# A change to a kernel

A Trainium2 kernel in raw Bass. Each change is traced through the code before it is run; then its result is given, and at the end why.

## The inputs

From the reference program:

~~~python
D_MODEL = 1024
BATCH = 1
SEQ = 256
DEPTH = 2
N_MIXERS = 3
BLOCK = 128
NORM_EPS = 1e-6
SB_HEADS = 16
SB_HEAD_DIM = 64
SB_WIDTH = SB_HEADS * SB_HEAD_DIM
MLA_HEADS = 8
MLA_NOPE_DIM = 128
MLA_ROPE_DIM = 64
MLA_QK_DIM = MLA_NOPE_DIM + MLA_ROPE_DIM
MLA_V_DIM = 128
MLA_Q_RANK = 256
MLA_KV_RANK = 128
MLA_WIDTH = MLA_HEADS * MLA_V_DIM
ROPE_THETA = 10000.0
SWA_HEADS = 16
SWA_KV_HEADS = 4
SWA_GROUP = SWA_HEADS // SWA_KV_HEADS
SWA_HEAD_DIM = 64
SWA_WINDOW = 128
SWA_WIDTH = SWA_HEADS * SWA_HEAD_DIM
DEPTH_2 = 1
GRID_W = 64
CTX_LEN = 256
N_MOD = 6
EPS = 1e-6
NEG_INF = -1e30
D_MIX = D_MODEL
NA_HEAD_DIM = 64
D_NA = D_MIX // 2
NA_HEADS = D_NA // NA_HEAD_DIM
NA_WIN_H = 8
NA_WIN_W = 16
RPB_H = 2 * NA_WIN_H - 1
RPB_W = 2 * NA_WIN_W - 1
D_HY = D_MIX // 4
HY_ORDER = 2
HY_SHORT = 3
HY_EMB = 33
HY_FILT = 64
HY_FAST_DECAY = 0.3
HY_SLOW_DECAY = 1.5
HY_TARGET = 1e-2
D_CF = D_MIX - D_NA - D_HY
CF_KERNEL = 31
D_IN = 3 * D_NA + (HY_ORDER + 1) * D_HY + 2 * D_CF
def setup_inputs(seed=0):
    out = dict(first_inputs(seed))
    for name, value in second_inputs(seed + 1).items():
        if name != "x":
            out[name + "_2"] = value
    return out
def setup_inputs(seed=0):
    import zlib
    import numpy as np
    out = dict(_drawn_inputs(seed))
    spreads = {}
    factors = {'l0_norm': 4.179,
     'l1_norm': 8.0,
     'l1_q_a_norm': 8.0,
     'l1_kv_a_norm': 8.0,
     'l1_q_head_norm': 8.0,
     'l1_k_head_norm': 8.0,
     'ctx_2': 2.844,
     'b_mod_2': 4.706,
     'norm1_g_2': 8.0,
     'norm2_g_2': 28.059,
     'na_rpb_2': 64.0,
     'hy_short_b_2': 21.529,
     'hy_filt_b1_2': 8.0,
     'hy_filt_freq_2': 8.0,
     'hy_filt_b2_2': 8.0,
     'cf_dw_b_2': 64.0,
     'cf_ln_g_2': 200.0,
     'cf_ln_b_2': 200.0,
     'final_norm_g_2': 25.26,
     'cf_dw_w_2': 3.109}
    for name, (base, spread) in spreads.items():
        noise = np.random.default_rng([zlib.crc32(name.encode()), seed]).standard_normal(out[name].shape)
        drawn = base * np.exp(spread * noise) if base else spread * noise
        out[name] = jnp.asarray(drawn.astype(out[name].dtype))
    for name, factor in factors.items():
        out[name] = (out[name] * factor).astype(out[name].dtype)
    return out
~~~

## The kernel

This version passes the check below. Parts that the changes do not touch are left out, as marked.

~~~python
import math
from collections import deque
from contextlib import ExitStack
import numpy as np
# ... lines 5 to 10 stand in the diff
T = 256
D = 1024
NEG = -1e30
NSLOT = 6
SLOT = 4096
TWO_PI = 2.0 * math.pi
MAGIC = 1.5 * 2.0 ** 23
COLS = {}
def _cols_layout():
    at = 0
# ... lines 21 to 27 left out
CONST = {}
def _const_layout():
    at = 0
# ... lines 31 to 36 left out
NCONST = _const_layout()
# ... lines 38 to 44 left out
    def activation(self, *a, **k):
        return lambda e: e.activation(*a, **k)
    def tensor_scalar(self, *a, **k):
        return lambda e: e.tensor_scalar(*a, **k)
    def tensor_tensor(self, *a, **k):
        return lambda e: e.tensor_tensor(*a, **k)
    def scalar_tensor_tensor(self, *a, **k):
        return lambda e: e.scalar_tensor_tensor(*a, **k)
    def tensor_copy(self, *a, **k):
        return lambda e: e.tensor_copy(*a, **k)
# ... lines 55 to 73 left out
class Queue:
    def __init__(self, name, sem):
        self.name, self.sem, self.n, self.items, self.seen = name, sem, 0, [], {}
    def waits(self, after):
        need = {}
        for tok in after:
            if tok is None:
                continue
            s, v = tok
            if self.seen.get(id(s), 0) < v:
                need[id(s)] = (s, max(v, need.get(id(s), (s, 0))[1]))
        for k, (s, v) in need.items():
            self.seen[k] = v
            self.items.append(("w", s, v))
    def __call__(self, fn, *after):
        self.waits(after)
        self.n += 1
        self.items.append(("i", fn(REC), self.sem, 1))
        return (self.sem, self.n)
    def dma(self, fn, sem, *after):
        self.waits(after)
        self.items.append(("i", fn(REC), sem, 16))
    def more(self, fn):
        self.items.append(("m", fn(REC)))
class Buf:
    def __init__(self, ap):
        self.ap, self.free = ap, ()
def build_program(nc, ins, outs, level=99):
# ... lines 102 to 109 stand in the diff
    act = Queue("act", sem("s_act"))
    dve = Queue("dve", sem("s_dve"))
# ... lines 112 to 126 stand in the diff
    BB = late[1][:, 10 * T:18 * T]
    R = late[2][:, NCONST:NCONST + 11 * T]
    at = CONST["fwd"][0]
    ring += [late[1][:, 0:SLOT], late[2][:, at:at + SLOT], late[0][:, 0:SLOT]]
    b16 = ctx.enter_context(nc.sbuf_tensor("b16", [128, 256], mybir.dt.bfloat16))
# ... lines 132 to 137 left out
    banks = [Buf(ctx.enter_context(nc.psum_tensor(f"ps{i}", [128, 512], F32))) for i in range(8)]
    turn = [0]
    rota = [5]
    def bank():
        b = banks[turn[0] % rota[0]]
        turn[0] += 1
        return b
    def c_(name, a=None, b=None):
        at, n = CONST[name]
        return CC[:, at + (a or 0):at + (n if b is None else b)]
    def p_(name, i=0, n=1):
        at, _ = COLS[name]
        return PC[:, at + i:at + i + n]
    def v3(t, c, w=T, at=0):
        return t[:, at:at + c * w].rearrange("p (c t) -> p c t", c=c)
    s_ld = {}
    def load(q, name, dst, src, *after):
        s = sem("s_ld_" + name)
# ... lines 156 to 162 left out
    def mark(name):
        MARKS.append((name, CNT[0], CNT[1]))
    slot_sem = [sem(f"s_ring{i}") for i in range(NSLOT + 3)]
    slot_uses = [0] * (NSLOT + 3)
    slot_free = [()] * (NSLOT + 3)
# ... lines 168 to 180 stand in the diff
    def rsq(ap, *k):
        act.items.append(("t", "sqrt_and_others"))
# ... lines 183 to 195 stand in the diff
        k1 = dve(lambda e: e.tensor_scalar(sm_r, b.ap[:, 0:T], -1.0 / dim, eps, ALU.mult, ALU.add), k, *smr_free[0])
        b.free = (k1,)
        k2 = rsq(sm_r, k1)
        ko = []
        for c in range(nch):
# ... lines 201 to 205 left out
        smr_free[0] = (k3,) if bias_of is None else (ko[-1], (dve.sem, dve.n))
# ... lines 207 to 210 left out
    def proj_T(W, kW, hsrc, kh, cols, nch, consume):
        for j0 in range(0, len(cols), 2):
            b = bank()
            js = cols[j0:j0 + 2]
            for n, j in enumerate(js):
                for c in range(nch):
                    first = n == 0 and c == 0
                    if c < nch - 1:
                        pe.waits([kW, kh[c]] + (list(b.free) if first else []))
                        pe.more(lambda e, n=n, j=j, c=c: mm(
                            e, b.ap[:, n * T:(n + 1) * T], W[:, c, j:j + 128], hsrc(c), c == 0, False))
                    else:
                        k = pe(lambda e, n=n, j=j, c=c: mm(
                            e, b.ap[:, n * T:(n + 1) * T], W[:, c, j:j + 128], hsrc(c), c == 0, True), kW, kh[c],
                            *(b.free if first else ()))
            b.free = consume(j0, b, k)
        return k
    def proj_tok(W, kW, hsrc, kh, t, a, n, nch, consume, order=None):
        b = bank()
        for c in range(nch):
            f = lambda e, c=c: mm(e, b.ap[:, 0:n], hsrc(c)[:, t * 128:(t + 1) * 128], W[:, c, a:a + n], c == 0, c == nch - 1)
            if c < nch - 1:
                pe.waits([kW, kh[c]] + (list(b.free) if c == 0 else []))
                pe.more(f)
            else:
                k = pe(f, kW, kh[c], *(b.free if c == 0 else ()))
        b.free = consume(b, k)
        return k
    fillers = []
    def fill(n=1):
# ... lines 241 to 260 stand in the diff
                    c = half * 4 + j0 + n
                    xc = xT[:, c * T:(c + 1) * T]
                    if scale_of is None:
                        kk = dve(lambda e, n=n, xc=xc: e.tensor_tensor(xc, b.ap[:, n * T:(n + 1) * T], xc, ALU.add), k, *k_extra)
                    else:
                        kk = dve(lambda e, n=n, xc=xc, c=c: e.scalar_tensor_tensor(
# ... lines 267 to 285 stand in the diff
    s2 = sil3[:, :, 0:2]
    cview = PC[:, COLS["c"][0]:COLS["c"][0] + 16].rearrange("p (c t) -> p c t", c=8)
    k_c0 = dve(lambda e: e.memset(sil[:, :], 0.0))
    k_c = act(lambda e: e.activation(s2, cview, ACT.Tanh, scale=0.5), k_pc, k_c0)
    k_c = dve(lambda e: e.scalar_tensor_tensor(s2, s2, 1.0, cview, ALU.add, ALU.mult), k_c)
# ... lines 291 to 293 left out
    def mod_piece(g, i):
        b = banks[5]
        def run():
            W, kW, slot = piece(I["w_mod_2"][0].rearrange("(c p) n -> p c n", p=128)[:, 2 * i:2 * i + 2, g * 2048:(g + 1) * 2048], 2, 2048)
            pe.waits([k_c, kW, *b.free])
# ... lines 299 to 307 left out
            if i == 3:
                k1 = act(lambda e: e.activation(mtmp.ap, b.ap[:, :], ACT.Copy), k, *mtmp.free, *k_spec)
# ... lines 310 to 312 left out
                src = b.ap[:, :].rearrange("p (j q r) -> p q j r", j=4, q=4)[:, :, :, 0:2]
                dst = mod[:, 32 * g:32 * g + 32].rearrange("p (q j r) -> p q j r", q=4, j=4)
# ... lines 315 to 323 left out
    def m_(group, c, ctx_=0):
        j = (group * 8 + c) * 2 + ctx_
        return mod[:, j:j + 1]
    def hyena_filters():
# ... lines 328 to 338 left out
        kk = BB[0:64, 1280:1536]
# ... lines 340 to 365 left out
        ks = []
        for t in range(2):
            bf, bb = bank(), bank()
            k1 = pe(lambda e: mm(e, bf.ap[:, :], h[:, t * 128:(t + 1) * 128], w3[:, 0:512], True), k, kw3, *bf.free)
# ... lines 370 to 375 left out
            k4 = dve(lambda e: e.tensor_tensor(o2(tmp), o2(bb.ap[:, :]), dcb, ALU.mult), k2, *(ks[-1:]))
            bf.free, bb.free = (k3,), (k4,)
            k5 = dve(lambda e: e.tensor_tensor(diff[:, t, :], summ[:, t, :], tmp, ALU.subtract), k3, k4)
            k6 = dve(lambda e: e.tensor_tensor(summ[:, t, :], summ[:, t, :], tmp, ALU.add), k5)
# ... lines 380 to 383 left out
        KA, KB, KC = v3(SPEC, 2, 512), v3(SPEC, 2, 512, at=1024), v3(SPEC, 1, 512, at=2048)
        last = []
        for dst, rhs, lhs in [(KA[:, 0, :], summ, lambda t: fw[:, t, 0:128]), (KA[:, 1, :], summ, lambda t: fw[:, t, 128:256]),
# ... lines 387 to 393 left out
            b.free = (k,)
            last.append(k)
            yield
        kz0 = pool(lambda e: e.memset(KB[0:1, 0, :], 0.0), last[2])
        k_spec.extend([kz0, *last])
# ... lines 399 to 405 stand in the diff
    kq = {}
# ... lines 407 to 447 stand in the diff
        abuf = [Buf(S[:, i * 384:(i + 1) * 384]) for i in range(4)]
        st = {}
        def stage_z(h0):
            bs = {}
            for h in (h0, h0 + 1):
                bs[h] = bank()
                pe.waits([kq[h // 2], kq[8 + h // 2], *bs[h].free])
# ... lines 455 to 460 left out
            for h in bs:
                b = bs[h]
                e_, L = e1[h % 4], Lb[h % 4]
                k0 = dve(lambda e: e.tensor_scalar(L.ap, b.ap[:, 0:384], 0.0, None, ALU.max), k, *L.free)
                k1 = dve(lambda e: e.scalar_tensor_tensor(e_.ap, b.ap[:, 0:384], 0.0, L.ap, ALU.min, ALU.subtract), k0, *e_.free)
                k2 = act(lambda e: e.activation(e_.ap, e_.ap, ACT.Exp), k1)
                k3 = act(lambda e: e.activation(e_.ap, e_.ap, ACT.Ln, bias=1.0), k2)
                k4 = pool(lambda e: e.tensor_tensor(L.ap, L.ap, e_.ap, ALU.add), k3)
                e_.free = (k4,)
                k6 = None
                for a in (0, 256):
                    k6 = pool(lambda e, a=a: e.tensor_tensor(L.ap[:, a:a + 128], L.ap[:, a:a + 128], c_("m01"), ALU.mult), k4, k_cc)
                st[h] = (b, L, k6, k4)
        def stage_c(h):
            b, L, k6, k4 = st[h]
            pe.waits([k6, k4])
# ... lines 477 to 482 left out
            k1 = dve(lambda e: e.tensor_tensor(a.ap, b.ap[:, 0:384], c_("cap"), ALU.min), k, *a.free)
# ... lines 484 to 486 left out
        ku = []
        def stage_o(h0):
            b = banks[6 + (h0 // 2) % 2]
            av = {h: st.pop(h) for h in (h0, h0 + 1)}
            for h in av:
                pe.waits([av[h][1], *b.free, kv[(0, h // 8)], kv[(1, h // 8)]])
            for h in av:
                o = b.ap[64 * (h % 2):64 * (h % 2) + 64, 0:256]
                pe.more(lambda e: mm(e, o, V[:, h * 64:h * 64 + 64], av[h][0].ap[:, 0:256], True, True, True))
            for h in av:
                o = b.ap[64 * (h % 2):64 * (h % 2) + 64, 128:256]
                k = pe(lambda e: mm(e, o, V[:, 1024 + h * 64:1088 + h * 64], av[h][0].ap[:, 256:384], False, True, True))
            for h in av:
                av[h][0].free = (k,)
            c = h0 // 2
            k3 = dve(lambda e: e.scalar_tensor_tensor(U[:, c * T:(c + 1) * T], b.ap[:, 0:256], 0.5,
                                                      G[:, c * T:(c + 1) * T], ALU.mult, ALU.mult), k, kg[c // 2], *k_spec)
            b.free = (k3,)
            ku.append(k3)
        for i in range(8 + 2):
            if i < 8:
# ... lines 508 to 540 stand in the diff
    latT = v3(R, 3, T)
    klt = []
    k_prev = None
    stat_k = []
    for t in range(2):
# ... lines 546 to 549 left out
        kb = dve(lambda e, t=t: e.tensor_scalar(sm[:, 41 + 4 * t:42 + 4 * t], sm[:, 33 + 4 * t:34 + 4 * t], 1.0 / 128, 1e-6, ALU.mult, ALU.add), k)
        k2 = rsq(sm[:, 40 + 4 * t:42 + 4 * t], ka, kb)
        ka = dve(lambda e, t=t: e.tensor_scalar(lat[t][:, 0:256], lat[t][:, 0:256], sm[:, 40 + 4 * t:41 + 4 * t], None, ALU.mult), k2)
        kb = dve(lambda e, t=t: e.tensor_scalar(lat[t][:, 256:384], lat[t][:, 256:384], sm[:, 41 + 4 * t:42 + 4 * t], None, ALU.mult), k2)
# ... lines 554 to 563 stand in the diff
        for j in range(3):
            b, o = (bq, j * T) if j < 2 else (bk, 0)
            k = pe(lambda e, t=t, j=j, b=b, o=o: e.transpose(b.ap[:, o + t * 128:o + t * 128 + 128], lat[t][:, j * 128:(j + 1) * 128], c_("ident")),
                   *stat_k[t], *(b.free if t == 0 else ()))
# ... lines 568 to 571 left out
        klq.append(dve(lambda e, j=j, b=b, o=o, g=g: e.tensor_scalar(latT[:, j, :], b.ap[:, o:o + T], g, None, ALU.mult), k))
    bq.free = bk.free = (klq[-1],)
# ... lines 574 to 587 left out
    for t in range(2):
        x_ = lat[t][:, 384:448]
        o = pe_rope[:, 64 * t:64 * t + 64]
        k = dve(lambda e, x_=x_: e.tensor_tensor(x_, x_, rowg[:, 64:128], ALU.mult), klat[t], k_rowg, stat_k[t][0])
        ka = dve(lambda e, t=t, x_=x_, o=o: e.tensor_tensor(o, x_, cosd(t), ALU.mult), k)
        kb = dve(lambda e, t=t, x_=x_: e.tensor_tensor(t1[:, 0:32], x_[:, 32:64], sind(t)[:, 0:32], ALU.mult), k, *kpe[-1:])
        kc = dve(lambda e, t=t, x_=x_: e.tensor_tensor(t1[:, 32:64], x_[:, 0:32], sind(t)[:, 32:64], ALU.mult), k)
        kpe.append(dve(lambda e, o=o: e.tensor_tensor(o, o, t1, ALU.add), ka, kb, kc))
# ... lines 596 to 602 left out
            def consume(b, k, t=t, g=g):
                o = qt[t][:, g * 384:(g + 1) * 384]
                s = sqb[nsq[0] % 2]
                nsq[0] += 1
                k1 = act(lambda e: e.activation(o, b.ap[:, 0:384], ACT.Copy), k, kpe[0], kpe[1], klq[2])
                k2 = act(lambda e: e.activation(s.ap[:, 0:384], b.ap[:, 0:384], ACT.Square), k, *s.free)
                k3 = dve(lambda e: e.tensor_reduce(ssq[:, t * 8 + 2 * g:t * 8 + 2 * g + 2],
                                                   s.ap[:, 0:384].rearrange("p (h d) -> p h d", h=2), AX.X, ALU.add), k2)
                s.free = (k3,)
                k_qt[(t, g)] = (k1, k3)
                return (k1, k2)
# ... lines 614 to 617 left out
    for t in range(2):
# ... lines 619 to 626 left out
        ka = dve(lambda e, tm2=tm2, tmp=tmp, sb_=sb_: e.tensor_tensor(tm2[:, :, 0:32], tmp[:, :, 32:64], sb_(0, 32), ALU.mult), k, *kqr[-1:])
        kb = dve(lambda e, tm2=tm2, tmp=tmp, sb_=sb_: e.tensor_tensor(tm2[:, :, 32:64], tmp[:, :, 0:32], sb_(32, 64), ALU.mult), k)
        kc = dve(lambda e, tmp=tmp, cb_=cb_: e.tensor_tensor(tmp, tmp, cb_, ALU.mult), ka, kb)
        kqr.append(dve(lambda e, qv=qv, tmp=tmp, tm2=tm2: e.tensor_tensor(qv, tmp, tm2, ALU.add), kc, ka, kb))
    for s in sqb:
        s.free = (kqr[-1],)
# ... lines 633 to 647 left out
        b.free = (k,)
        k_qnT[hp] = k
    qr2 = R[:, 5 * T:5 * T + 512]
    for t in range(2):
# ... lines 652 to 656 left out
        kk = dve(lambda e, b=b, t=t: e.tensor_copy(qrT[:, :, t * 128:(t + 1) * 128], b.ap[:, :].rearrange("p (c t) -> p c t", c=4)), k, (pe.sem, pe.n))
        b.free = (kk,)
# ... lines 659 to 665 left out
    trans_done = (pe.sem, pe.n)
    for t in range(2):
        for g in range(4):
            def consume(b, k, t=t, g=g):
                bb = b.ap[:, :].rearrange("p (h d) -> p h d", h=2)
                o = ktk[t][:, g * 256:(g + 1) * 256].rearrange("p (h d) -> p h d", h=2)
                vv = V[:, t * 1024 + g * 256:t * 1024 + (g + 1) * 256].rearrange("p (h d) -> p h d", h=2)
                s = sqb[nsq[0] % 2]
                nsq[0] += 1
                k1 = act(lambda e: e.activation(o, bb[:, :, 0:128], ACT.Copy), k, trans_done, *kqr)
                k2 = act(lambda e: e.activation(s.ap[:, 0:256].rearrange("p (h d) -> p h d", h=2), bb[:, :, 0:128], ACT.Square), k, *s.free, k_r2)
                k3 = dve(lambda e: e.tensor_reduce(ssk[:, t * 8 + 2 * g:t * 8 + 2 * g + 2],
                                                   s.ap[:, 0:256].rearrange("p (h d) -> p h d", h=2), AX.X, ALU.add), k2)
                k4 = dve(lambda e: e.tensor_copy(vv, bb[:, :, 128:256]), k)
                s.free = (k3,)
                k_kt[(t, g)] = (k1, k3)
                kvv[(t, g)] = k4
                return (k1, k2, k4)
# ... lines 684 to 708 left out
        kk = act(lambda e: e.activation(krT[:, :, t * 128:(t + 1) * 128], b.ap[:, :].rearrange("p (c t) -> p c t", c=4), ACT.Copy), k)
        b.free = (kk,)
# ... lines 711 to 718 left out
        b.free = (k,)
        k_knT[hp] = k
    k_alltr = (pe.sem, pe.n)
    def mla_attention():
        pb = [Buf(S[:, i * 384:(i + 1) * 384]) for i in range(3)]
        pt = [Buf(R[:, 5 * T + i * 384:5 * T + (i + 1) * 384]) for i in range(3)]
        for x_ in pb + pt:
            x_.free = (k_alltr,)
        st = {}
        ku = []
        s8 = lambda h, j: sm[:, 128 + (h % 4) * 8 + j:129 + (h % 4) * 8 + j]
        r0 = [k_b16, klq[2], k_qrT[(0, 0)], k_qrT[(1, 0)], k_knT[("r", 0)], k_knT[("r", 1)]]
        def stage_s(h):
# ... lines 732 to 736 left out
            pe.waits([k_qnT[h // 2], k_knT[h // 2], *r0, *b.free])
# ... lines 738 to 759 left out
        def stage_t(h):
            p, ke = st[h]
            b = bank()
            pe.waits([*ke, *b.free])
# ... lines 764 to 771 left out
        def stage_o(h):
            q, k2 = st.pop(h)
            b = bank()
            pe.waits([k2, *b.free, kvv[(0, h // 2)], kvv[(1, h // 2)]])
            pe.more(lambda e: mm(e, b.ap[:, 0:256], V[:, h * 128:(h + 1) * 128], q.ap[:, 0:256], True, True, True))
            k = pe(lambda e: mm(e, b.ap[:, 128:256], V[:, 1024 + h * 128:1024 + (h + 1) * 128], q.ap[:, 256:384], False, True, True))
            q.free = (k,)
            k3 = dve(lambda e: e.scalar_tensor_tensor(U[:, h * T:(h + 1) * T], b.ap[:, 0:256], 0.5, G[:, h * T:(h + 1) * T], ALU.mult, ALU.mult),
                     k, kg[h // 2], k_alltr)
            b.free = (k3,)
            ku.append(k3)
        for i in range(8 + 3):
# ... lines 784 to 787 left out
            if 0 <= i - 2 < 8:
                stage_t(i - 2)
            if 0 <= i - 3 < 8:
                stage_o(i - 3)
# ... lines 792 to 798 stand in the diff
    k_rw = load(sp, "rw", rw[:, :].rearrange("p (c e) -> p c e", c=8), I["router_w_2"][0].rearrange("(c p) e -> p c e", p=128))
    wmask = A[:, 15 * T:16 * T]
    gs = sm[:, 192:216]
    modv = mod[:, :].rearrange("p (g c t) -> p g c t", g=6, t=2)
# ... lines 803 to 805 left out
    def sc_(c):
        return S[:, c * T:(c + 1) * T]
    state = {}
    def ctx_norm():
        fill(max(0, len(fillers) - 8))
# ... lines 811 to 826 stand in the diff
    CF = A[:, 12 * T:12 * T + 572].rearrange("p (c t) -> p c t", c=2)
    CT = v3(R, 6)
    cy = v3(R, 2, T, at=6 * T)
    kz1 = pool(lambda e: e.memset(HU[:, :, 0:1], 0.0), k_old)
# ... lines 831 to 835 left out
    def consume_mix(ch, b, k):
        bb = b.ap[:, :].rearrange("p (c t) -> p c t", c=2)
        if ch < 6:
            k2 = act(lambda e: e.activation(HU[:, ch:ch + 2, 1:257], bb, ACT.Copy), k, k_old)
            k_hu[ch] = k_hu[ch + 1] = k2
            return (k2,)
        if ch == 6:
            o = CF[:, :, 15:271]
            k2 = act(lambda e: e.activation(o, bb, ACT.Copy), k, k_old)
            aglu[0] = k2
            return (k2,)
        tg = v3(A, 2, T, at=8 * T)
        k2 = act(lambda e: e.activation(tg, bb, ACT.Tanh, scale=0.5), k, k_old)
        for c in range(2):
            k_cf.append(dve(lambda e, c=c: e.scalar_tensor_tensor(CF[:, c, 15:271], tg[:, c, :], 1.0, CF[:, c, 15:271], ALU.add, ALU.mult), k2, aglu[0]))
# ... lines 851 to 859 stand in the diff
        kk = dve(lambda e, c=c: e.tensor_scalar(CT[:, c, :], HU[:, c, 0:256], p_("sw", 3 * c), p_("sb", c), ALU.mult, ALU.add), k_hu[c], kz1, k_old)
        for j in (1, 2):
            kk = dve(lambda e, c=c, j=j: e.scalar_tensor_tensor(CT[:, c, :], HU[:, c, j:j + 256], p_("sw", 3 * c + j), CT[:, c, :], ALU.mult, ALU.add), kk)
        k_ct.append(kk)
    kcy = [None, None]
    for j in range(31):
        for c in range(2):
            if j == 0:
                kcy[c] = dve(lambda e, c=c: e.tensor_scalar(cy[:, c, :], CF[:, c, 0:256], p_("cw", c), None, ALU.mult), *k_cf, kz2, k_old)
            else:
                kcy[c] = dve(lambda e, c=c, j=j: e.scalar_tensor_tensor(cy[:, c, :], CF[:, c, j:j + 256], p_("cw", 2 * j + c), cy[:, c, :], ALU.mult, ALU.add), kcy[c])
    qkT = v3(A, 12)
# ... lines 872 to 900 stand in the diff
    rpb = I["rpb"]
    def load_bias(h):
        b = bias[h % 4]
        for r in range(4):
            src = bass.AP(rpb.tensor, h * 465 + (7 - r) * 31 + 15 - 63, [[1, 64], [31, 4], [1, 64]])
            dst = b.ap[64 * (r % 2):64 * (r % 2) + 64, (r // 2) * 256:(r // 2) * 256 + 256].rearrange("p (a c) -> p a c", a=4)
            sp.dma(lambda e: e.dma_start(dst, src), bsem[h % 4], *b.free)
# ... lines 908 to 915 left out
    KA, KB, KC = v3(SPEC, 2, 512), v3(SPEC, 2, 512, at=1024), SPEC[:, 2048:2560]
    kmix = [None] * 8
    def hyena_run():
        Zt = v3(G, 2)
        Y = v3(G, 4, T, at=2 * T)
# ... lines 921 to 923 left out
        for n in range(2):
# ... lines 925 to 946 left out
            k4 = dve(lambda e: e.tensor_tensor(Y[:, 2:4, :], c2(br.ap[:, :]), KB[:, :, sl], ALU.mult), kr)
            k5 = dve(lambda e: e.tensor_tensor(tmp[:, 0, :], bi.ap[:, 0:256], KC[:, sl], ALU.mult), k3)
            k6 = dve(lambda e: e.tensor_tensor(tmp[:, 1, :], bi.ap[:, 256:512], KA[:, 1, sl], ALU.mult), k3)
# ... lines 950 to 966 left out
        kmix[4], kmix[5] = kn
# ... lines 968 to 978 left out
        b.free = (ky[1],)
# ... lines 980 to 985 left out
        b.free = (k,)
# ... lines 987 to 996 left out
    def na_attention(steps):
        pb = [Buf(hT[:, i * 512:(i + 1) * 512]) for i in range(4)]
        pt = [Buf(S[:, i * 512:(i + 1) * 512]) for i in range(4)]
        for x_ in pb + pt:
# ... lines 1001 to 1003 left out
        def stage_s(u0):
# ... lines 1005 to 1007 left out
            for u, h in us.items():
                bs[u] = bank()
                pe.waits([k_q[hp], k_q[4 + hp], k_q[8 + hp], k_bias[h], *bs[u].free])
# ... lines 1011 to 1044 left out
        def stage_o(u0):
            hp, t = u0 // 4, (u0 // 2) % 2
            b = banks[6 + hp % 2]
            q = {u: st.pop(u) for u in (u0, u0 + 1)}
            pe.waits([*k_v, *b.free, *[x_[1] for x_ in q.values()]])
            for j in range(4):
                for u in q:
                    p0 = 64 * (u % 2)
                    h = 2 * hp + u % 2
                    k = pe(lambda e: mm(e, b.ap[p0:p0 + 64, t * 128:(t + 1) * 128], V[:, j * 512 + h * 64:j * 512 + h * 64 + 64],
                                        q[u][0].ap[:, j * 128:(j + 1) * 128], j == 0, j == 3))
            for u in q:
                q[u][0].free = (k,)
            if t == 1:
                k3 = dve(lambda e: e.tensor_copy(U[:, hp * T:(hp + 1) * T], b.ap[:, 0:256]), k, k_old)
                b.free = (k3,)
                kmix[hp] = k3
        def step():
            if steps:
                try:
                    next(steps[0])
# ... lines 1066 to 1080 stand in the diff
    for s_ in steps:
        for _ in s_:
            pass
    if level == 25:
        s5 = sem("s_dbg")
        sp.dma(lambda e: e.dma_start(O["dbg"], U[:, :]), s5, *kmix)
# ... lines 1087 to 1098 stand in the diff
    mark("route")
    k_old = (pe.sem, pe.n)
    kh, _ = rms_T(xc, 8, D, kx, lambda c: gs[:, 16 + c:17 + c], hc, lambda c: m_(3, c))
    b = bank()
    for t in range(2):
# ... lines 1104 to 1112 left out
    b.free = (k,)
# ... lines 1114 to 1125 left out
    b.free = (k,)
    k_ht = []
    for t in range(2):
        for c0 in (0, 4):
            b = bank()
            for c in range(c0, c0 + 4):
                kk = pe(lambda e: e.transpose(b.ap[:, (c - c0) * 128:(c - c0 + 1) * 128], hc(c)[:, t * 128:(t + 1) * 128], c_("ident")), kh[c], *b.free)
            kk = act(lambda e: e.activation(V[:, t * 1024 + c0 * 128:t * 1024 + c0 * 128 + 512], b.ap[:, :], ACT.Copy), kk, k_old)
# ... lines 1134 to 1142 left out
    for t in range(2):
        k1 = pe(lambda e: e.transpose(b.ap[:, t * 16:(t + 1) * 16], slot[:, t * 128:(t + 1) * 128], c_("ident")[0:16, 0:16]), k, *b.free)
    GM = v3(S, 2, 512)
    gx = [Buf(S[:, 1024 + i * T:1024 + (i + 1) * T]) for i in range(2)]
    k_gm = []
    io = c_("iota").unsqueeze(1).broadcast_to([128, 16, 32])
    ko_ = (act.sem, act.n)
    for t in range(2):
        g3 = GM[:, t, :].rearrange("p (e j) -> p e j", e=16)
        k2 = dve(lambda e: e.tensor_tensor(g3, b.ap[:, t * 16:(t + 1) * 16].unsqueeze(2).broadcast_to([128, 16, 32]), io, ALU.is_equal), k1, k_old, kh[0])
        k_gm.append(k2)
# ... lines 1154 to 1176 stand in the diff
    W1, W3, W2 = I["expert_w1_2"][0], I["expert_w3_2"][0], I["expert_w2_2"][0]
    rowv = lambda w_: w_.rearrange("(c p) n -> p c n", p=128)
    yb, gb = banks[4:6], banks[6:8]
    ksc = []
    def scatter(ex, ky):
# ... lines 1182 to 1191 left out
        ysb.free = (k,)
        s_.free = (k,)
    prev = None
    for ex in range(16):
        a_, u_ = banks[2 * (ex % 2)], banks[2 * (ex % 2) + 1]
# ... lines 1197 to 1203 stand in the diff
                                          W[:, c, q * 512:(q + 1) * 512], i4 == 0 and c == 0, i4 == 3 and c == 1, True)
                        if c == 1 and q == 3:
                            k = pe(fn)
                        else:
                            pe.more(fn)
# ... lines 1209 to 1211 left out
        h_ = hs[ex % 2]
        k1 = act(lambda e: e.activation(h_.ap, a_.ap[:, :], ACT.Tanh, scale=0.5), ka, *h_.free)
        k2 = dve(lambda e: e.scalar_tensor_tensor(h_.ap, h_.ap, 1.0, a_.ap[:, :], ALU.add, ALU.mult), k1)
        k3 = dve(lambda e: e.scalar_tensor_tensor(h_.ap, h_.ap, 0.5, u_.ap[:, :], ALU.mult, ALU.mult), k2, k)
# ... lines 1216 to 1221 stand in the diff
        h_.free = (k,)
        t_ = ht[ex % 2]
        k4 = act(lambda e: e.activation(t_.ap, b.ap[:, :], ACT.Copy), k, *t_.free)
        b.free = (k4,)
        b = gb[1]
        s_ = sg[ex % 2]
        g_ = gx[ex % 2]
        for t in range(2):
            src = GM[:, t, ex * 32:(ex + 1) * 32].unsqueeze(1).broadcast_to([128, 4, 32])
# ... lines 1231 to 1233 left out
        g_.free = (k,)
        k5 = act(lambda e: e.activation(s_.ap, b.ap[:, 0:256], ACT.Copy), k, *s_.free)
        b.free = (k5,)
        for fq in range(4):
            W, kW, i = piece(rowv(W2[ex])[:, 4 * fq:4 * fq + 4, :], 4, 1024)
            pe.waits([kW, k4, *yb[0].free, *yb[1].free])
# ... lines 1240 to 1248 left out
        t_.free = (k,)
        ky = []
        for half in range(2):
            kk = act(lambda e: e.activation(ysb.ap[:, half * 512:(half + 1) * 512], yb[half].ap[:, :], ACT.Copy), k, *ysb.free)
# ... lines 1253 to 1261 left out
    ko, _ = rms_T(xc, 8, D, kx, lambda c: p_("final", c), oT)
    xout = []
    for half in range(2):
        s = sem(f"s_out{half}")
# ... lines 1266 to 1271 left out
def finish(nc, L):
    I, O = L["I"], L["O"]
    sp, sem = L["sp"], L["sem"]
    if "xout" not in L:
        s = sem("s_out")
# ... lines 1277 to 1279 left out
        if L["level"] == 0:
            s2 = sem("s_out2")
# ... lines 1282 to 1321 left out
    half = 32
# ... lines 1323 to 1348 left out
    for name, (at, n) in CONST.items():
# ... lines 1350 to 1368 left out
        at, n = COLS[name]
        out[:, at:at + n] = a
    ch = lambda v: np.asarray(v).reshape(-1, 128).T
# ... lines 1372 to 1420 left out
~~~

## The check

Each version is built for the chip and then run in the instruction-level simulator with its race detector on. The run must end, and the outputs must be finite and agree with the reference within bounds. A version can fail by a data race, a semaphore race, a deadlock, NaN or inf, wrong values, a read of memory that it has not written, or a refusal by the build. The simulator fills memory that was never written with NaN and refuses most reads of bytes that still belong to an earlier tile.

## Change 1, to the kernel above

~~~diff
--- before.py
+++ after.py
@@ -5,6 +5,7 @@
 import concourse.bass as bass
 from concourse import mybir
 F32 = mybir.dt.float32
+F32R = mybir.dt.float32r
 ALU = mybir.AluOpType
 ACT = mybir.ActivationFunctionType
 AX = mybir.AxisListType
@@ -102,8 +103,13 @@
     with ExitStack() as ctx:
         _program(nc, ins, outs, ctx, level)
 def _program(nc, I, O, ctx, level):
-    def sb(name, n, p=128):
-        return ctx.enter_context(nc.sbuf_tensor(name, [p, n], F32))
+    twins = {}
+    def sb(name, n, p=128, rounded=False):
+        at = (nc.sbuf_base + 31) // 32 * 32
+        t = ctx.enter_context(nc.sbuf_tensor(name, [p, n], F32))
+        if rounded:
+            twins[name] = nc.alloc_sbuf_tensor_at(name + "_r", [p, n], F32R, offset=at)
+        return t
     def sem(name):
         return ctx.enter_context(nc.semaphore(name))
     pe = Queue("pe", sem("s_pe"))
@@ -112,15 +118,15 @@
     pool = Queue("pool", sem("s_pool"))
     sp = Queue("sp", None)
     out_sems = []
-    ring = [sb(f"ring{i}", SLOT) for i in range(NSLOT)]
-    late = [sb(f"late{i}", n) for i, n in enumerate((16 * T, 18 * T, NCONST + 11 * T))]
+    ring = [sb(f"ring{i}", SLOT, rounded=True) for i in range(NSLOT)]
+    late = [sb(f"late{i}", n, rounded=True) for i, n in enumerate((16 * T, 18 * T, NCONST + 11 * T))]
     xT = sb("xT", 8 * T)
-    hT = sb("hT", 8 * T)
+    hT = sb("hT", 8 * T, rounded=True)
     A = late[0]
     V = sb("V", 8 * T)
-    G = sb("G", 8 * T)
-    U = sb("U", 8 * T)
-    S = sb("S", 8 * T)
+    G = sb("G", 8 * T, rounded=True)
+    U = sb("U", 8 * T, rounded=True)
+    S = sb("S", 8 * T, rounded=True)
     CC = late[2][:, 0:NCONST]
     PC = sb("PC", NCOL)
     SPEC = late[1][:, 0:10 * T]
@@ -168,13 +174,100 @@
     order = deque(range(NSLOT))
     def piece(src, c, n):
         i = order.popleft()
-        order.append(i)
         dst = ring[i][:, 0:c * n].rearrange("p (c n) -> p c n", c=c)
         sp.dma(lambda e: e.dma_start(dst, src), slot_sem[i], *slot_free[i])
         slot_uses[i] += 1
         return dst, (slot_sem[i], 16 * slot_uses[i]), i
     def done_with(i, *toks):
         slot_free[i] = toks
+        assert i not in order
+        order.append(i)
+    todo, opened, emitted, taken = deque(), [], [0], [0]
+    AHEAD = 2
+    def r_(ap):
+        return bass.AP(twins[ap.tensor.name], ap.offset, ap.ap)
+    def plan(src, n, lo_q):
+        todo.append((src, n, lo_q))
+    def open_piece():
+        src, n, lo_q = todo.popleft()
+        W, kW, i = piece(src, 8, n)
+        i2 = order.popleft()
+        m = (n + 255) // 256
+        base = opened[-1]["base"] + opened[-1]["m"] if opened else 0
+        opened.append(dict(W=W, kW=kW, i=(i, i2), q=lo_q, k=[], m=m, n=n, base=base,
+                           H=ring[i2][:, 0:8 * n].rearrange("p (c n) -> p c n", c=8), free=slot_free[i2]))
+    def emit_chunk():
+        if not opened or emitted[0] == opened[-1]["base"] + opened[-1]["m"]:
+            open_piece()
+        p = [p for p in opened if len(p["k"]) < p["m"]][0]
+        a = 256 * len(p["k"])
+        z = min(a + 256, p["n"])
+        w_, h_ = p["W"][:, :, a:z], p["H"][:, :, a:z]
+        k1 = act(lambda e: e.activation(r_(h_), w_, ACT.Copy), p["kW"], *p["free"])
+        k2 = p["q"](lambda e: e.tensor_tensor(r_(w_), w_, r_(h_), ALU.subtract), k1, p["kW"])
+        p["k"].append((k1, k2))
+        emitted[0] += 1
+    def take():
+        if taken[0] == len(opened):
+            open_piece()
+        taken[0] += 1
+        return opened[taken[0] - 1]
+    def need(p, j):
+        while emitted[0] < p["base"] + j + 1 or (emitted[0] < p["base"] + j + 1 + AHEAD and (todo or emitted[0] < opened[-1]["base"] + opened[-1]["m"])):
+            emit_chunk()
+        return p["k"][j]
+    def parts(hi, lo, kh, c):
+        return ((0, hi(c), kh[c]), (0, lo(c), kh[c]), (1, hi(c), kh[c]))
+    def split_h(src, hi, ks, lo_q=None, k_free=()):
+        out = []
+        for c, k in enumerate(ks):
+            k1 = act(lambda e: e.activation(r_(hi(c)), src(c), ACT.Copy), k, *k_free)
+            out.append(((lo_q or dve)(lambda e: e.tensor_tensor(r_(src(c)), src(c), r_(hi(c)), ALU.subtract), k1, k), k1))
+        return out
+    def sproj_T(p, hi, lo, kh, consume, last=True):
+        for j in range(p["m"]):
+            kk = need(p, j)
+            b = bank()
+            pe.waits([*kk, *b.free])
+            for n in range(2):
+                a = j * 256 + n * 128
+                for c in range(8):
+                    pe.waits(kh[c])
+                    H, L = p["H"][:, c, a:a + 128], p["W"][:, c, a:a + 128]
+                    o = b.ap[:, n * T:(n + 1) * T]
+                    pe.more(lambda e: mm(e, o, r_(H), r_(hi(c)), c == 0, False))
+                    pe.more(lambda e: mm(e, o, r_(H), r_(lo(c)), False, False))
+                    f = lambda e: mm(e, o, r_(L), r_(hi(c)), False, c == 7)
+                    if c < 7:
+                        pe.more(f)
+                    else:
+                        k = pe(f)
+            b.free = consume(2 * j, b, k)
+        if last:
+            for i in p["i"]:
+                done_with(i, k)
+        return k
+    def sproj_tok(p, hi, lo, kh, t, consume, last=True):
+        n = p["n"]
+        for j in range(p["m"]):
+            pe.waits(need(p, j))
+        b = bank()
+        pe.waits(b.free)
+        for c in range(8):
+            pe.waits(kh[c])
+            ts = slice(t * 128, (t + 1) * 128)
+            pe.more(lambda e: mm(e, b.ap[:, 0:n], r_(hi(c)[:, ts]), r_(p["H"][:, c, :]), c == 0, False))
+            pe.more(lambda e: mm(e, b.ap[:, 0:n], r_(hi(c)[:, ts]), r_(p["W"][:, c, :]), False, False))
+            f = lambda e: mm(e, b.ap[:, 0:n], r_(lo(c)[:, ts]), r_(p["H"][:, c, :]), False, c == 7)
+            if c < 7:
+                pe.more(f)
+            else:
+                k = pe(f)
+        b.free = consume(b, k)
+        if last:
+            for i in p["i"]:
+                done_with(i, k)
+        return k
     def wview(w, a, n):
         return w.rearrange("(c p) n -> p c n", p=128)[:, :, a:a + n]
     mm = lambda e, o, l, r, st, sp_=True, sk=False: e.matmul(o, l, r, start=st, stop=sp_, skip_group_check=sk)
@@ -183,13 +276,15 @@
         k = act(lambda e: e.activation(ap, ap, ACT.Sqrt), *k)
         act.items.append(("t", "exp_and_others"))
         return dve(lambda e: e.reciprocal(ap, ap), k)
-    def rms_T(src, nch, dim, k_src, scale_of, out, bias_of=None, eps=1e-6, scr=None, k_scr=(), nfill=0):
+    def rms_T(src, nch, dim, k_src, scale_of, out, bias_of=None, eps=1e-6, scr=None, k_scr=(), nfill=0, mid=None):
         scr = scr if scr is not None else v3(S, 8)
         b = bank()
         ks = []
         for c in range(nch):
             ks.append(act(lambda e, c=c: e.activation(scr[:, c, :], src(c), ACT.Square),
                           k_src[c], *(k_scr if c == 0 else ())))
+        if mid is not None:
+            mid()
         for c in range(nch):
             k = pe(lambda e, c=c: mm(e, b.ap[:, 0:T], c_("nones"), scr[:, c, :], c == 0, c == nch - 1),
                    ks[c], *(b.free if c == 0 else ()), k_on)
@@ -241,20 +336,19 @@
         for _ in range(n):
             if fillers:
                 fillers.pop(0)()
-    def gate_T(W, kW, h_, kh, cols, nch, dst, ch0, k_free=()):
+    def gate_T(p, hi, lo, kh, dst, ch0):
         ks = []
         def consume(j0, b, k):
             o = v3(dst, 8)[:, ch0 + j0:ch0 + j0 + 2, :]
             bb = b.ap[:, :].rearrange("p (c t) -> p c t", c=2)
-            k1 = act(lambda e: e.activation(o, bb, ACT.Tanh, scale=0.5), k, *k_free)
+            k1 = act(lambda e: e.activation(o, bb, ACT.Tanh, scale=0.5), k)
             k2 = dve(lambda e: e.scalar_tensor_tensor(o, o, 1.0, bb, ALU.add, ALU.mult), k1)
             ks.append(k2)
             return (k2,)
-        k = proj_T(W, kW, h_, kh, cols, nch, consume)
+        k = sproj_T(p, hi, lo, kh, consume)
         return k, ks
-    def out_proj(ws, u, ku, scale_of, k_extra=(), hook=None):
+    def out_proj(hi, lo, ku, scale_of, k_extra=(), hook=None):
         for half in range(2):
-            W, kW, i = ws[half]
             def consume(j0, b, k, half=half):
                 kk = None
                 for n in range(2):
@@ -267,19 +361,35 @@
                             xc, b.ap[:, n * T:(n + 1) * T], scale_of(c), xc, ALU.mult, ALU.add), k, *k_extra)
                     kx[c] = kk
                 return (kk,)
-            k = proj_T(W, kW, u, ku, [0, 128, 256, 384], 8, consume)
-            done_with(i, k)
+            k = sproj_T(take(), hi, lo, ku, consume)
             if half == 0 and hook is not None:
                 hook()
-    def halves(w):
-        return [piece(wview(w, half * 512, 512), 8, 512) for half in range(2)]
     def xc(c):
         return xT[:, c * T:(c + 1) * T]
     def hc(c):
         return hT[:, c * T:(c + 1) * T]
     kx = [k_xh[0]] * 4 + [k_xh[1]] * 4
     w = I["l0_w_in"]
-    first = [piece(wview(w, a, 256), 8, 256) for a in (0, 256)]
+    for a in (0, 256):
+        plan(wview(w, a, 256), 256, pool)
+    for a in range(512, 4096, 512):
+        plan(wview(w, a, 512), 512, dve)
+    for a in (0, 512):
+        plan(wview(I["l0_w_out"], a, 512), 512, dve)
+    plan(wview(I["l1_w_in"], 0, 448), 448, dve)
+    for a in (448, 960):
+        plan(wview(I["l1_w_in"], a, 512), 512, dve)
+    for a in (0, 512):
+        plan(wview(I["l1_w_out"], a, 512), 512, dve)
+    w = I["w_in_2"][0]
+    for a, n in ((1536, 512), (2048, 512), (2560, 256)):
+        plan(wview(w, a, n), n, dve)
+    for a in (0, 512, 1024):
+        plan(wview(w, a, 512), 512, pool)
+    for a in (0, 512):
+        plan(wview(I["w_out_2"][0], a, 512), 512, dve)
+    open_piece()
+    open_piece()
     k_cc = load(sp, "cc", CC[:, 128:], I["consts"][:, 128:])
     sil = BB[:, 1792:2048]
     sil3 = sil[:, :].rearrange("p (c t) -> p c t", c=8)
@@ -399,7 +509,9 @@
     def kb0(t):
         return v3(CC, 2, 512, at=CONST["fwd"][0])[:, t, 256:384]
     k_spec = []
-    kh, _ = rms_T(xc, 8, D, kx, lambda c: p_("l0_norm", c), hc, scr=v3(A, 8))
+    kh, _ = rms_T(xc, 8, D, kx, lambda c: p_("l0_norm", c), hc, scr=v3(A, 8), mid=emit_chunk)
+    hi = lambda c: R[:, c * T:(c + 1) * T]
+    kh = split_h(hc, hi, kh)
     hy_steps = hyena_filters()
     mark("l0")
     w = I["l0_w_in"]
@@ -407,41 +519,38 @@
     qk = v3(A, 16)
     for grp, (a, sc) in enumerate(((0, 0.125), (1024, 1.0))):
         for half in range(2):
-            ws = first if grp == half == 0 else [piece(wview(w, a + half * 512, 512), 8, 512)]
             def consume(j0, b, k, grp=grp, half=half, sc=sc):
                 ch = grp * 8 + half * 4 + j0
                 o = A[:, ch * T:(ch + 2) * T]
                 k2 = act(lambda e: e.activation(o, b.ap[:, :], ACT.Copy, scale=sc), k)
                 kq[ch] = kq[ch + 1] = k2
                 return (k2,)
-            for j, (W, kW, i) in enumerate(ws):
-                k = proj_T(W, kW, hc, kh, [0, 128, 256, 384][:W.shape[2] // 128], 8,
-                           consume if j == 0 else lambda j0, b, k: consume(j0 + 2, b, k))
-                done_with(i, k)
+            k = sproj_T(take(), hi, hc, kh, consume)
+            if grp == half == 0:
+                k = sproj_T(take(), hi, hc, kh, lambda j0, b, k: consume(j0 + 2, b, k))
             next(hy_steps, None)
             next(hy_steps, None)
     kv = {}
     for half in range(2):
-        W, kW, i = piece(wview(w, 2048 + half * 512, 512), 8, 512)
+        p = take()
         for t in range(2):
             def consume(b, k, t=t, half=half):
                 k2 = dve(lambda e: e.tensor_copy(V[:, t * 1024 + half * 512:t * 1024 + half * 512 + 512], b.ap[:, :]), k)
                 kv[(t, half)] = k2
                 return (k2,)
-            k = proj_tok(W, kW, hc, kh, t, 0, 512, 8, consume)
-        done_with(i, k)
+            k = sproj_tok(p, hi, hc, kh, t, consume, t == 1)
     kg = []
     for half in range(2):
-        W, kW, i = piece(wview(w, 3072 + half * 512, 512), 8, 512)
-        k, ks = gate_T(W, kW, hc, kh, [0, 128, 256, 384], 8, G, half * 4)
+        k, ks = gate_T(take(), hi, hc, kh, G, half * 4)
         kg += ks
-        done_with(i, k)
     for _ in hy_steps:
         pass
     act.items.append(("t", "natural_log_exp_and_others"))
     k_hdone = (pe.sem, pe.n)
     def sb_attention():
         e1 = [Buf(R[:, i * 384:(i + 1) * 384]) for i in range(4)]
+        for x_ in e1:
+            x_.free = (k_hdone,)
         Lb = [Buf(hT[:, i * 384:(i + 1) * 384]) for i in range(4)]
         for x_ in Lb:
             x_.free = (k_hdone,)
@@ -508,33 +617,36 @@
                 stage_z(2 * i)
             if i in (0, 8):
                 fill()
+            if 0 <= i - 2 < 8:
+                stage_o(2 * i - 4)
             if 0 <= i - 1 < 8:
                 stage_c(2 * i - 2)
                 stage_c(2 * i - 1)
-            if 0 <= i - 2 < 8:
-                stage_o(2 * i - 4)
         return ku
     mark("l0attn")
     ku = sb_attention()
     mark("l0out")
-    out_proj(halves(I["l0_w_out"]), lambda c: U[:, c * T:(c + 1) * T], ku, None)
+    uc = lambda c: U[:, c * T:(c + 1) * T]
+    hi = lambda c: A[:, c * T:(c + 1) * T]
+    out_proj(hi, uc, split_h(uc, hi, ku), None)
     if level == 1:
         return finish(nc, locals())
     mark("l1")
     kh, _ = rms_T(xc, 8, D, kx, lambda c: p_("l1_norm", c), hc, nfill=2)
+    k_o = (pe.sem, pe.n)
+    kh = split_h(hc, hi, kh)
     k_b16 = act(lambda e: e.activation(causb, c_("caus"), ACT.Copy), act(lambda e: e.activation(identb, c_("ident"), ACT.Copy), k_cc))
     k_rowg = load(sp, "rowg", rowg[:, :], I["rowg"].broadcast_to([128, 128]))
     w = I["l1_w_in"]
-    W, kW, i = piece(wview(w, 0, 448), 8, 448)
+    p = take()
     lat = [S[:, 0:448], S[:, 448:896]]
     klat = []
     for t in range(2):
         def consume(b, k, t=t):
-            k2 = act(lambda e: e.activation(lat[t], b.ap[:, 0:448], ACT.Copy), k, kh[-1])
+            k2 = act(lambda e: e.activation(lat[t], b.ap[:, 0:448], ACT.Copy), k)
             klat.append(k2)
             return (k2,)
-        k = proj_tok(W, kW, hc, kh, t, 0, 448, 8, consume)
-    done_with(i, k)
+        k = sproj_tok(p, hi, hc, kh, t, consume, t == 1)
     sq = S[:, 1024:1472]
     st_ = sm[:, 32:64]
     latT = v3(S, 3, T, at=1472 - 192)
@@ -554,10 +666,8 @@
         stat_k.append((ka, kb))
     kg = []
     def gate(half):
-        W, kW, i = piece(wview(w, 448 + half * 512, 512), 8, 512)
-        k, ks = gate_T(W, kW, hc, kh, [0, 128, 256, 384], 8, G, half * 4)
+        k, ks = gate_T(take(), hi, hc, kh, G, half * 4)
         kg.extend(ks)
-        done_with(i, k)
     gate(0)
     bq, bk = bank(), bank()
     for t in range(2):
@@ -792,7 +902,8 @@
         return ku
     mark("mla")
     ku = mla_attention()
-    ws = halves(I["l1_w_out"])
+    need(take(), 0)
+    taken[0] -= 1
     k_s = (act.sem, act.n), (dve.sem, dve.n), (pe.sem, pe.n)
     k_ctx = load(sp, "ctx", v3(S, 8), I["ctxT"].rearrange("(c p) t -> p c t", p=128), *k_s)
     k_wm = load(sp, "wm", A[:, 15 * T:16 * T], I["wmask"], *k_s)
@@ -811,16 +922,20 @@
         kg_ = [gain(0, 1, 0, "norm1"), gain(1, 1, 1, "norm1")]
         state["gain"] = kg_
         state["khc"], _ = rms_T(sc_, 8, D, [k_ctx] * 8, lambda c: gs[:, 8 + c:9 + c], sc_, lambda c: m_(0, c, 1),
-                                scr=v3(A, 8), k_scr=k_s)
+                                scr=v3(V, 8), k_scr=k_s)
     mark("l1out")
-    out_proj(ws, lambda c: U[:, c * T:(c + 1) * T], ku, None, hook=ctx_norm)
+    out_proj(hi, uc, split_h(uc, hi, ku), None, hook=ctx_norm)
     if level == 2:
         return finish(nc, locals())
     khc = state["khc"]
     k_old = (pe.sem, pe.n)
-    kh, _ = rms_T(xc, 8, D, kx, lambda c: gs[:, c:c + 1], hc, lambda c: m_(0, c), scr=v3(A, 8), k_scr=(k_old, *khc), nfill=12)
+    kh, _ = rms_T(xc, 8, D, kx, lambda c: gs[:, c:c + 1], hc, lambda c: m_(0, c), scr=v3(V, 8), k_scr=(k_old, *khc), nfill=12)
+    hi = uc
+    kh = split_h(hc, hi, kh, None, (k_old,))
     k_gain = gain(2, 4, 0, "norm2")
     k_mods = (pe.sem, pe.n)
+    hi_c = lambda c: BB[:, c * T:(c + 1) * T]
+    khc = split_h(sc_, hi_c, khc, pool, (k_mods,))
     w = I["w_in_2"][0]
     mark("l2")
     HU = G[:, 0:6 * 258].rearrange("p (c t) -> p c t", c=6)
@@ -851,9 +966,7 @@
         return (k2,)
     ch = 0
     for a, n in ((1536, 512), (2048, 512), (2560, 256)):
-        W, kW, i = piece(wview(w, a, n), 8, n)
-        k = proj_T(W, kW, hc, kh, list(range(0, n, 128)), 8, lambda j0, b, k, ch=ch: consume_mix(ch + j0, b, k))
-        done_with(i, k)
+        k = sproj_T(take(), hi, hc, kh, lambda j0, b, k, ch=ch: consume_mix(ch + j0, b, k))
         ch += n // 128
     k_ct = []
     for c in range(6):
@@ -872,29 +985,28 @@
     k_q = {}
     for src, off, a, sc in ((0, 0, 0, 0.125), (0, 4, 512, 1.0), (1, 8, 512, 1.0)):
         if src == 0:
-            W, kW, i = piece(wview(w, a, 512), 8, 512)
+            p = take()
         def consume(j0, b, k, off=off, sc=sc):
             k2 = act(lambda e: e.activation(qkT[:, off + j0:off + j0 + 2, :], b.ap[:, :].rearrange("p (c t) -> p c t", c=2), ACT.Copy, scale=sc),
                      k, *k_cf)
             k_q[off + j0] = k_q[off + j0 + 1] = k2
             return (k2,)
-        hs, kk = (sc_, khc) if src else (hc, kh)
-        k = proj_T(W, kW, hs, kk, [0, 128, 256, 384], 8, consume)
-        done_with(i, k)
-    W, kW, i = piece(wview(w, 1024, 512), 8, 512)
+        k = sproj_T(p, *((hi_c, sc_, khc) if src else (hi, hc, kh)), consume, off != 4)
+    p = take()
     k_v = []
-    for t in range(4):
+    for t in (2, 3, 0, 1):
         def consume(b, k, t=t):
             k2 = act(lambda e: e.activation(V[:, t * 512:(t + 1) * 512], b.ap[:, :], ACT.Copy), k, k_old)
             k_v.append(k2)
             return (k2,)
-        k = proj_tok(W, kW, sc_ if t >= 2 else hc, khc if t >= 2 else kh, t % 2, 0, 512, 8, consume)
-    done_with(i, k)
+        k = sproj_tok(p, *((hi_c, sc_, khc) if t >= 2 else (hi, hc, kh)), t % 2, consume, t == 1)
+        if t == 3:
+            k_cx = k
     k_proj = k
     rota[0] = 6
     bias = [Buf(BB[:, i * 512:(i + 1) * 512]) for i in range(4)]
     for b_ in bias:
-        b_.free = (k_mods,)
+        b_.free = (k_cx,)
     bsem = [sem(f"s_bias{i}") for i in range(4)]
     buse = [0] * 4
     k_bias = {}
@@ -1066,15 +1178,15 @@
                 except StopIteration:
                     steps.pop(0)
         for i in range(8 + 2):
+            step()
             if i < 8:
                 stage_s(2 * i)
+            if 0 <= i - 2 < 8:
+                stage_o(2 * i - 4)
             step()
             if 0 <= i - 1 < 8:
                 stage_t(2 * i - 2)
                 stage_t(2 * i - 1)
-            step()
-            if 0 <= i - 2 < 8:
-                stage_o(2 * i - 4)
     steps = [hyena_run(), cf_run()]
     mark("na")
     na_attention(steps)
@@ -1087,12 +1199,15 @@
         sp.items.append(("w", s5, 16))
         return finish(nc, locals())
     mark("l2out")
-    ws = halves(I["w_out_2"][0])
+    hi = lambda c: G[:, c * T:(c + 1) * T]
+    ku = split_h(uc, hi, kmix, None, ((dve.sem, dve.n), (pool.sem, pool.n), (pe.sem, pe.n)))
+    p = take()
+    need(p, p["m"] - 1)
+    taken[0] -= 1
     done = tuple((q.sem, q.n) for q in (pe, act, dve, pool))
     for i in range(NSLOT, NSLOT + 3):
-        order.insert(NSLOT - 2 + i - NSLOT, i)
-        slot_free[i] = done
-    out_proj(ws, lambda c: U[:, c * T:(c + 1) * T], kmix, lambda c: m_(2, c))
+        done_with(i, *done)
+    out_proj(hi, uc, ku, lambda c: m_(2, c))
     mark("end")
     if level == 3:
         return finish(nc, locals())
@@ -1154,23 +1269,31 @@
     b.free = (k2,)
     xe = [(hT if c < 4 else G)[:, c % 4 * 512:c % 4 * 512 + 512] for c in range(8)]
     k_tr = (pe.sem, pe.n)
-    k_xe = []
-    for c in range(8):
-        b = bank()
-        for t in range(2):
-            k = pe(lambda e: mm(e, b.ap[:, :], V[:, t * 1024 + c * 128:t * 1024 + (c + 1) * 128], GM[:, t, :], t == 0, t == 1),
-                   k_gm[t], *k_ht, *b.free)
-        if c % 2:
-            k = act(lambda e: e.activation(xe[c], b.ap[:, :], ACT.Copy), k, k_tr)
-        else:
-            k = dve(lambda e: e.tensor_copy(xe[c], b.ap[:, :]), k, k_tr)
-        b.free = (k,)
-        k_xe.append(k)
+    k_xe = {}
+    def gather(g, bs):
+        ks = []
+        for c in range(8):
+            b = bs[c // 4]
+            for t in range(2):
+                k = pe(lambda e: mm(e, b.ap[:, c % 4 * 128:c % 4 * 128 + 128], V[:, t * 1024 + c * 128:t * 1024 + (c + 1) * 128],
+                                    GM[:, t, g * 128:(g + 1) * 128], t == 0, t == 1), k_gm[t], *k_ht, *b.free)
+            if c % 4 == 3:
+                o = (hT, G)[c // 4][:, 0:2048].rearrange("p (c n) -> p c n", c=4)[:, :, g * 128:(g + 1) * 128]
+                i_ = b.ap[:, :].rearrange("p (c n) -> p c n", c=4)
+                if c == 3:
+                    k = act(lambda e: e.activation(o, i_, ACT.Copy), k, k_tr)
+                else:
+                    k = dve(lambda e: e.tensor_copy(o, i_), k, k_tr)
+                b.free = (k,)
+                ks.append(k)
+        k_xe[g] = tuple(ks)
+        return (pe.sem, pe.n)
+    gather(0, banks[6:8])
     mark("moe")
     sg = [Buf(R[:, (8 + i) * T:(9 + i) * T]) for i in range(2)]
     k_old = (pe.sem, pe.n)
-    hs = [Buf(V[:, i * 512:(i + 1) * 512]) for i in range(2)]
-    ht = [Buf(V[:, (2 + i) * 512:(3 + i) * 512]) for i in range(2)]
+    hs = [Buf(S[:, 1536:2048]), Buf(V[:, 0:512])]
+    ht = [Buf(U[:, 1024:1536]), Buf(V[:, 512:1024])]
     ysb = Buf(U[:, 0:1024])
     for x_ in hs + ht + sg + gx + [ysb]:
         x_.free = (k_old,)
@@ -1197,7 +1320,7 @@
         for w_, b in ((W1, a_), (W3, u_)):
             for i4 in range(4):
                 W, kW, i = piece(rowv(w_[ex])[:, 2 * i4:2 * i4 + 2, :], 2, 2048)
-                pe.waits([kW, *k_xe, *b.free])
+                pe.waits([kW, *k_xe[ex // 4], *b.free])
                 for c in range(2):
                     for q in range(4):
                         fn = lambda e: mm(e, b.ap[32 * q:32 * q + 32, :], xe[2 * i4 + c][:, ex * 32:ex * 32 + 32],
@@ -1216,6 +1339,11 @@
         a_.free, u_.free = (k2,), (k3,)
         if prev is not None:
             scatter(*prev)
+        if ex == 0:
+            for g in (1, 2, 3):
+                k_g = gather(g, gb)
+            for x_ in (hs[1], ht[1]):
+                x_.free = (k_g,)
         b = gb[0]
         for j in range(4):
             k = pe(lambda e: e.transpose(b.ap[:, j * 128:(j + 1) * 128], h_.ap[:, j * 128:(j + 1) * 128], c_("ident")), k3, *b.free)
~~~

### Trace

1. Hunks in order.
- `F32R`, `twins` and `sb(..., rounded=True)`: a float32r alias at the same address for ring0-5, late0-2, hT, G, U and S.
- `piece`/`done_with`: a slot returns to `order` only at `done_with`.
- Planner: `plan`, `open_piece` (2 slots), `emit_chunk`, `need`, `take`.
- `split_h`, `sproj_T`, `sproj_tok`: three-matmul products.
- `rms_T` gains `mid`; `gate_T` and `out_proj` use planned pieces.
- l0: hi in R, `e1` gets `k_hdone`, `stage_o` moves before `stage_c`.
- l0out, l1 and l1out: hi in A. rms scratch moves from A to V.
- l2: hi in U, context hi in BB, V tiles in order 2,3,0,1, bias waits on `k_cx`.
- NA: `stage_o` and `step` move.
- l2out: hi in G, late slots via `done_with`.
- MoE: gather per group of 4 experts, new `hs`/`ht` homes.

2. Aliases. `r_` looks up `twins[ap.tensor.name]`. The operands it receives are R (late2), A (late0), BB (late1), U, G, S, hT and ring pieces. Each is created with `rounded=True`, and late ring slices keep their parent tensor. xT, V and PC never reach `r_`. Both matmul operands are float32r. H is written through `r_(h_)` and L through `r_(w_)`, so every operand is produced as float32r. The in-place subtract reads and writes exactly the same elements. Element size is unchanged, so offset and steps carry over.

3. Does `order.popleft()` ever meet an empty deque? Six slots. Two `open_piece()` calls take 0..3. `need(p0,0)` wants emitted ≥ 3; chunks 0 and 1 belong to pieces 0 and 1, chunk 2 opens piece 2 and takes 4 and 5. All six are in use, then `done_with` frees two before anything else asks. Piece 1 needs emitted 4, already-open piece 2. For m=2 pieces, j=1 wants base+4, so two pieces (4 slots) are open. Middle odd case: 2048 (m=2), 2560 (m=1), 0 (m=2). At j=1 of 2048, base+4 covers 2560 and chunk 0 of the next: six slots exactly. The `nfill=12` calls lie before it. Then 2560 with j=0 wants base+3, no opening. At the l1 hook, half 0 is done, so 2 slots are held and `mod_piece` has four. Its `done_with` is in lines left out.

4. Double return: `assert i not in order`. The 512 piece is used at off 4 and off 8. `last = off != 4` gives False, then True. The V piece returns only at `t == 1`, which is the last of (2,3,0,1). One return each.

5. Slot reuse. The DMA into `i` waits for `slot_free[i]`; act's write of H waits for `p["free"]`, captured at opening. Both are PE tokens after all reads, and TensorE matmuls complete in program order. `slot_sem` counts only DMAs: the next one on that semaphore follows a PE token that comes after the previous `kW`. No two DMAs share a count in flight. `pe.waits(need(...))` carries both k1 and k2.

6. Can emission ahead deadlock? Every token waited for belongs to an instruction already appended, including `(q.sem, q.n)`. Python order is thus a valid total order across the queues, so no cycle forms.

7. PSUM flags. In `sproj_T` the n=1 group starts after the n=0 group ends; its start clears bits but not data. The gather packs four 128-column groups in a bank, each closed before the next starts. The same rule leaves the earlier columns intact.

8. R as hi in l0: read by PE until the gates. `e1` in R waits for `k_hdone`, taken after them. Whether `hyena_filters` keeps scratch in R is left out; the printed `U[...]` write waiting on `*k_spec` points at U.

9. A as hi at l0out. act writes `hi(0)` after `ku[0]` only. Are q chunks still being read? The last Exp on act waits for dve k1, which waits for `stage_z` of heads 14 and 15. act is in order behind it, closing the question. In l1, `kh` comes through the ones-matmul on PE, later than the out projection, so A is free again. `pe_rope`'s home is in lines left out. For l1out the last attention activation similarly follows the last score matmul.

10. V as scratch: `k_s` has the PE token after MLA's last V read; the second use waits for `k_old` and `khc`. Later V writes wait for a projection token on PE, behind the ones-matmuls. hi stays in A during `ctx_norm`, which now avoids A; wmask is A[15T:16T], outside 0..8T.

11. l2. hi in U waits for `k_old`; `stage_o` overwrites U after a PE token later than the projections. `hi_c` covers BB including `sil` at 1792; it waits for `k_mods`, taken after the modulation fills. Bias DMAs wait for `k_cx`, PE after context tiles 2 and 3, and the context K projection came earlier.

12. Loop moves. At trip i=2 `stage_o(0)` pops heads 0,1, which `stage_c` finished at i=1. At i=9 `stage_o(14)` follows i=8's `stage_c(14)`,(15). NA has the same indices with `stage_t`. Buffers: head 4 reuses buffer 0 at i=3, whose free token was set at i=2. The hyena generator's banks across yields lie in lines left out.

13. l2out: G waits for dve, pool and PE tokens. The late slots use `done` over all four engines before weights land; out_proj reads only G and U. Slots held: four of six before the late ones join.

14. MoE. `xe[c]` columns g*128..g*128+127 are experts 4g..4g+3, matching `k_xe[ex // 4]`. Groups 1..3 are gathered at ex 0, before ex 4. V is still read there, so `hs[1]`, `ht[1]` wait for `k_g` and are first used at ex 1. `hs[0]` is S[1536:2048], past GM (0..1023) and gx (1024..1535). `ht[0]` is U[1024:1536], past ysb. `gb` frees are updated by each gather. Other residents of U's upper half would be in lines left out.

15. Values: hi·hi + lo·hi + hi·lo loses only the lo·lo product and the rounding of lo, both small. Routing choices are the sensitive point.

16. Weighing: no printed line gives a fault. The riskiest new access is act writing H into a reused slot, closed by `*p["free"]`; next is hi over live A, closed by the act order in step 9. Remaining doubt sits in unseen scratch homes and the float32r accuracy. The forecast is a pass.

Verdict before the run: it passes the check (chance of passing: 73 in 100).

### Result

The version passed the check.

## Why change 1 passed

A near version read memory that it had not written, or went out of bounds:

~~~text
RuntimeError: Attempt to read data for sbuf tensor ring1 (id: 8) accessed memory that's potentially conflicting with
  - ring1_r_50 (line 111, 
~~~

From that version to this one:

~~~diff
--- before.py
+++ after.py
@@ -205,5 +205,5 @@
         w_, h_ = p["W"][:, :, a:z], p["H"][:, :, a:z]
         k1 = act(lambda e: e.activation(r_(h_), w_, ACT.Copy), p["kW"], *p["free"])
-        k2 = p["q"](lambda e: e.tensor_tensor(r_(w_), w_, h_, ALU.subtract), k1, p["kW"])
+        k2 = p["q"](lambda e: e.tensor_tensor(r_(w_), w_, r_(h_), ALU.subtract), k1, p["kW"])
         p["k"].append((k1, k2))
         emitted[0] += 1
@@ -223,5 +223,5 @@
         for c, k in enumerate(ks):
             k1 = act(lambda e: e.activation(r_(hi(c)), src(c), ACT.Copy), k, *k_free)
-            out.append(((lo_q or dve)(lambda e: e.tensor_tensor(r_(src(c)), src(c), hi(c), ALU.subtract), k1, k), k1))
+            out.append(((lo_q or dve)(lambda e: e.tensor_tensor(r_(src(c)), src(c), r_(hi(c)), ALU.subtract), k1, k), k1))
         return out
     def sproj_T(p, hi, lo, kh, consume, last=True):
~~~

The easiest place to break was the name under which shared bytes are read. `nc.alloc_sbuf_tensor_at(name + "_r", ...)` lays a float32r tensor over each float32 one made with `rounded=True`, and `emit_chunk` writes H through `r_(h_)`. The next instruction subtracts H from W. In this version it reads `r_(h_)`, the name of the last writer. Its other input, `w_`, was last written by the DMA under the plain name. `split_h` keeps the same pattern with `src(c)` and `r_(hi(c))`. The matmuls then read both parts through `r_`.

The near version differs only in the second input: `h_` and `hi(c)` under the plain names. Its run stopped with a read of `ring1` "potentially conflicting with" `ring1_r_50`. The first two `open_piece()` calls take ring0 with ring1, then ring2 with ring3, so ring1 is the H slot of the first piece. The subtract in `emit_chunk` is the likely reader; the message as printed does not name the instruction.

The deciding rule comes from the check and the message: the simulator refuses most reads through one tensor of bytes last written through an overlapping one. The waits are identical in both versions, so ordering was not the fault. The near version on a chip: not run.

The trace in hindsight. Step 2 came nearest: it checked the written names and the matmul operands, but never asked under which name the subtract reads H.
Step 5, "Both are PE tokens after all reads": `slot_free` starts as `()`, and the late slots get `done` from pe, act, dve and pool.
Step 13, "out_proj reads only G and U": it also reads `p["H"]`, `p["W"]`, xT and the `m_(2, c)` scales.
Step 8's home for the filter scratch was a guess. Steps 3, 9, 12 and 14 leaned partly on left-out lines. The pass settles, for the simulator, the doubts on scratch homes and on float32r accuracy within the bounds.

To carry over. When a change lays a second tensor of another dtype over the same SBUF bytes, follow each read, the elementwise ones included, and check that it uses the name under which those bytes were last written.
